# A change to a kernel

A Trainium2 kernel in Tile for eight cores. Each change is traced through the code before it is run; then its result is given, and at the end why.

## The inputs

From the reference program:

~~~python
D_MODEL = 1024
BATCH = 1
SEQ = 512
DEPTH = 2
CHUNK = 64
ROPE_THETA = 10000.0
EPS = 1e-6
NEG = -1e30
N_BRANCH = 3
A_HEADS = 8
A_KV_HEADS = 2
A_HEAD_DIM = 64
A_WINDOW = 128
A_WIN_CHUNKS = A_WINDOW // CHUNK
A_WIDTH = A_HEADS * A_HEAD_DIM
A_KV_WIDTH = A_KV_HEADS * A_HEAD_DIM
B_HEADS = 4
B_KEY_DIM = 64
B_VAL_DIM = 128
B_GATE_RANK = 16
B_GATE_TAU = 16.0
B_KW = B_HEADS * B_KEY_DIM
B_WIDTH = B_HEADS * B_VAL_DIM
C_HEADS = 8
C_Q_RANK = 256
C_KV_RANK = 128
C_NOPE = 64
C_ROPE = 32
C_V = 64
C_WIDTH = C_HEADS * C_V
Q_BLOCK = 128
IN_SIZES = (
    A_WIDTH, A_KV_WIDTH, A_KV_WIDTH, A_WIDTH,
    B_KW, B_KW, B_WIDTH, B_GATE_RANK, B_WIDTH,
    C_Q_RANK, C_KV_RANK, C_ROPE, C_WIDTH,
    N_BRANCH * D_MODEL,
)
IN_WIDTH = sum(IN_SIZES)
kernel_name = "hybrid_swa_gla_mla_gated_merge"
_drawn_inputs = setup_float32
def setup_float32(seed: int = 0) -> dict:
    key = jax.random.key(0)
    ks = jax.random.split(key, 18)
    f32 = jnp.float32
    def nrm(k, shape, scale):
        return jax.random.normal(k, shape, f32) * scale
    return {
        "x": nrm(ks[0], (BATCH, SEQ, D_MODEL), 1.0),
        "norm_g": 1.0 + nrm(ks[1], (DEPTH, D_MODEL), 0.02),
        "w_in": nrm(ks[2], (DEPTH, D_MODEL, IN_WIDTH), D_MODEL ** -0.5),
        "a_sinks": nrm(ks[3], (DEPTH, A_HEADS), 0.5),
        "w_oa": nrm(ks[4], (DEPTH, A_WIDTH, D_MODEL), A_WIDTH ** -0.5),
        "w_alpha": nrm(ks[5], (DEPTH, B_GATE_RANK, B_KW), B_GATE_RANK ** -0.5),
        "b_alpha": nrm(ks[6], (DEPTH, B_KW), 0.1),
        "b_head_g": 1.0 + nrm(ks[7], (DEPTH, B_VAL_DIM), 0.02),
        "w_ob": nrm(ks[8], (DEPTH, B_WIDTH, D_MODEL), B_WIDTH ** -0.5),
        "cq_g": 1.0 + nrm(ks[9], (DEPTH, C_Q_RANK), 0.02),
        "w_uq": nrm(ks[10], (DEPTH, C_Q_RANK, C_HEADS * (C_NOPE + C_ROPE)), C_Q_RANK ** -0.5),
        "ckv_g": 1.0 + nrm(ks[11], (DEPTH, C_KV_RANK), 0.02),
        "w_ukv": nrm(ks[12], (DEPTH, C_KV_RANK, C_HEADS * (C_NOPE + C_V)), C_KV_RANK ** -0.5),
        "w_oc": nrm(ks[13], (DEPTH, C_WIDTH, D_MODEL), C_WIDTH ** -0.5),
        "w_out": nrm(ks[14], (DEPTH, D_MODEL, D_MODEL), D_MODEL ** -0.5),
        "final_g": 1.0 + nrm(ks[15], (D_MODEL,), 0.02),
    }
def setup_float32(seed=0):
    import zlib
    import numpy as np
    out = dict(_drawn_inputs(seed))
    spreads = {}
    factors = {'norm_g': 2.807,
     'a_sinks': 64.0,
     'b_alpha': 2.679,
     'b_head_g': 6.168,
     'cq_g': 8.0,
     'ckv_g': 8.0,
     'final_g': 8.214}
    for name, (base, spread) in spreads.items():
        noise = np.random.default_rng([zlib.crc32(name.encode()), seed]).standard_normal(out[name].shape)
        drawn = base * np.exp(spread * noise) if base else spread * noise
        out[name] = __import__('jax').numpy.asarray(drawn.astype(out[name].dtype))
    for name, factor in factors.items():
        out[name] = (out[name] * factor).astype(out[name].dtype)
    return out
def setup_inputs():
    return {k: jnp.asarray(v).astype(jnp.bfloat16) for k, v in setup_float32(0).items()}
~~~

## The kernel

This version passes the check below. Parts that the changes do not touch are left out, as marked.

~~~python
import numpy as np
from einops import rearrange as _er
from concourse import mybir, bass
F32 = mybir.dt.float32
F16 = mybir.dt.float16
BF = mybir.dt.bfloat16
ACT = mybir.ActivationFunctionType
ALU = mybir.AluOpType
AX = mybir.AxisListType
GROUPS = [list(range(8))]
EPS = 1e-6
SEQ, DM, L = 512, 1024, 2
O_QA, O_KA, O_VA, O_GA = 0, 512, 640, 768
O_QB, O_KB, O_VB, O_AB, O_GB = 1280, 1536, 1792, 2304, 2320
O_CL, O_GC, O_MG = 2832, 3248, 3760
SC_A = 64.0 ** -0.5
SC_C = 96.0 ** -0.5
def input_shard_spec():
    ax = ("core_a", "core_b", "hbm")
    return {
        "x": (None, ax, None),
        "w_oa": (None, None, ax),
        "w_ob": (None, None, ax),
        "w_oc": (None, None, ax),
        "w_out": (None, None, ax),
    }
def _tables():
    pos = np.arange(SEQ, dtype=np.float32)
    def ang(dim):
        inv = np.float32(10000.0) ** (-np.arange(0, dim, 2, dtype=np.float32) / np.float32(dim))
        return pos[:, None] * inv[None, :].astype(np.float32)
# ... lines 32 to 63 left out
    return cmat, cs_a, tc_rows, kr_rows, msk, sel.reshape(1024, 512)
class _K:
    pass
class View:
    def __init__(s, tile, idx, chain):
        s.tile, s.idx, s.chain = tile, idx, chain
    @property
    def shape(s):
        return s.idx.shape
    def __getitem__(s, i):
        return View(s.tile, s.idx[i], s.chain + (("__getitem__", (i,), {}),))
    def rearrange(s, p, **kw):
        return View(s.tile, _er(s.idx, p, **kw), s.chain + (("rearrange", (p,), kw),))
    def unsqueeze(s, d):
        return View(s.tile, np.expand_dims(s.idx, d), s.chain + (("unsqueeze", (d,), {}),))
    def broadcast_to(s, sh):
        return View(s.tile, np.broadcast_to(s.idx, tuple(sh)), s.chain + (("broadcast_to", (sh,), {}),))
    def mask(s):
        m = np.zeros(s.tile.cells, bool)
        m[s.idx[::16].ravel()] = True
        return m
    def real(s):
        r = s.tile.get()
        for name, a, kw in s.chain:
            r = getattr(r, name)(*a, **kw)
        return r
class LTile(View):
    def __init__(s, shape, dt, name, pool=None, tag=None, real=None, ready=0.0):
        f = int(np.prod(shape[1:]))
        idx = ((np.arange(shape[0]) // 32)[:, None] * f + np.arange(f)[None, :]).reshape(shape)
        View.__init__(s, s, idx, ())
        s.cells = ((shape[0] - 1) // 32 + 1) * f
        s.dims, s.dt, s.name, s.pool, s.tag, s.ready = shape, dt, name, pool, tag, ready
        s.obj, s.log, s.ops, s.bank = real, [], [], None
    def get(s):
        if s.obj is None:
            tag = f"bank{s.bank}" if s.pool.psum else s.tag
            s.obj = s.pool.p.tile(s.dims, s.dt, name=s.name, tag=tag)
        return s.obj
def _real(a):
    return a.real() if isinstance(a, View) else a
class Op:
    def __init__(s, eng, fn, reads, writes, cost):
        s.eng, s.fn, s.reads, s.writes, s.cost = eng, fn, reads, writes, cost
        s.deps, s.succ, s.tbl, s.lat, s.tail = set(), [], None, None, 0.0
def _dsize(dt):
    return 4 if dt == F32 else 2
def _cost(eng, meth, out, ins_, kw):
    n = int(np.prod(out.shape[1:]))
    if eng == "PE":
        n = int(np.prod(out.shape[1:]))
        c = max(0.07, n * 0.00055)
        return c * (3 if any(_dsize(v.tile.dt) == 4 for v in ins_) else 1)
    src = max([n] + [int(np.prod(v.shape[1:])) for v in ins_])
    if eng == "ACT":
        return 0.052 + src / 1200.0 + (0.09 if kw.get("accum_out") is not None else 0.0)
    if eng == "DVE":
        slow = any(_dsize(v.tile.dt) == 4 for v in ins_ + [out] if int(np.prod(v.shape[1:])) > 1)
        if meth == "reciprocal":
            return 0.1
        if slow:
            return 0.07 + src / 960.0
        return 0.07 + src / (960.0 if meth == "scalar_tensor_tensor" else 1920.0)
    if meth == "tensor_tensor" and kw.get("_pow"):
        return 0.35 + 0.16 * n
    return 0.12 + src / 520.0
LTile.pool_psum = property(lambda s: s.pool is not None and s.pool.psum)
LAT = 0.2
class _Pool:
    def __init__(s, p, psum):
        s.p, s.psum = p, psum
class _Eng:
    def __init__(s, g, eng, real):
        s.g, s.eng, s.real_eng = g, eng, real
    def __getattr__(s, meth):
        def call(*a, **kw):
            out = a[0] if a else kw["out"]
            writes = [out] + ([kw["accum_out"]] if kw.get("accum_out") is not None else [])
            reads = [v for v in list(a[1:]) + [kw[x] for x in kw if x not in ("out", "accum_out")] if isinstance(v, View)]
            ckw = dict(kw)
            if any(v is ALU.pow for v in a):
                ckw["_pow"] = True
            cost = _cost(s.eng, meth, out, reads, ckw)
            def fn():
                getattr(s.real_eng, meth)(*[_real(v) for v in a], **{x: _real(kw[x]) for x in kw})
            op = Op(s.eng, fn, reads, writes, cost)
            f = [v for v in a if v in (ACT.Softplus, ACT.Exp, ACT.Tanh)] if s.eng == "ACT" else []
            op.tbl = ("sp" if f[0] == ACT.Softplus else "exp") if f else None
            s.g.add(op)
        return call
class Graph:
    def __init__(g, tc, sb, ps):
        g.tc, g.nc = tc, tc.nc
        g.sb, g.pp = _Pool(sb, False), _Pool(ps, True)
        g.ops, g.tags = [], {}
        g.vector = _Eng(g, "DVE", g.nc.vector)
        g.scalar = _Eng(g, "ACT", g.nc.scalar)
        g.tensor = _Eng(g, "PE", g.nc.tensor)
        g.gpsimd = _Eng(g, "POOL", g.nc.gpsimd)
        g.loads, g.iters = [], 30
    def wrap(g, tile, shape, dt, name, ready=0.0):
        return LTile(shape, dt, name, real=tile, ready=ready)
    def tile(g, shape, dt, name, tag=None):
        t = LTile(shape, dt, name, pool=g.sb, tag=tag or name)
        g.tags.setdefault(t.tag, []).append(t)
        return t
    def ps(g, shape, dt=F32, name="ps"):
        return LTile(shape, dt, name, pool=g.pp)
    def add(g, op):
        op.i = len(g.ops)
        g.ops.append(op)
        op.ready0 = 0.0
        for kind, views in (("r", op.reads), ("w", op.writes)):
            for v in views:
                t = v.tile
                op.ready0 = max(op.ready0, t.ready)
                if t.obj is None and op not in t.ops:
                    t.ops.append(op)
                m = v.mask()
                for o, om, ok in t.log:
                    if o is not op and (kind == "w" or ok == "w") and (m & om).any():
                        op.deps.add(o)
        if op.eng == "PE":
            t = op.writes[0].tile
            if getattr(t, "last_pe", None) is not None:
                op.deps.add(t.last_pe)
            t.last_pe = op
        for kind, views in (("r", op.reads), ("w", op.writes)):
            for v in views:
                v.tile.log.append((op, v.mask(), kind))
    def send(g, dst, src, name, after=(), **pat):
        n = int(np.prod(src.shape)) * _dsize(src.tile.dt)
        a2a = "rearrange" in pat
        seg = n // src.shape[0] // (8 if a2a else 1)
        bts = n if a2a else 8 * n
        cost = bts / 360e3 * (2 if seg < 512 else 1)
        def fn():
            d = dst.real()
            with g.tc.collective(replica_groups=GROUPS, shared_outs=[d], sems=1, stream=name) as cc:
                c = cc.remote_dma_broadcast_einops(d, src.real(), remote_sem=cc.sems[0], **pat)
                cc.wait_inc(cc.sems[0], c, acquire=[d])
        trig = Op("POOL", fn, [src], [dst], 0.1)
        g.add(trig)
        trig.deps.update(after)
        op = Op("DMA", lambda: None, [], [dst], cost)
        op.lat = 0.4
        g.add(op)
        return trig
    def load(g, dst, src):
        n = int(np.prod(dst.shape))
        last = int(dst.shape[-1])
        if last == int(dst.tile.dims[-1]):
            last = n // int(dst.shape[0])
        b = _dsize(dst.tile.dt)
        op = Op("DMA", lambda: g.nc.sync.dma_start(out=dst.real(), in_=src), [], [dst], n * b / 360e3 * (2 if last * b < 512 else 1))
        op.lat = 0.9
        g.add(op)
        if g.loads:
            op.deps.add(g.loads[-1])
        g.loads.append(op)
        op.ready0 = 1.2 + 0.37 * len(g.loads)
    def store(g, dst, src):
        op = Op("SP", lambda: g.nc.sync.dma_start(out=dst, in_=src.real()), [src], [], 0.8)
        op.tail = 2.0
        g.add(op)
    def forward(g):
        for o in g.ops:
            o.left = len(o.deps)
            o.rt = o.ready0
        for t in g.ptiles:
            t.remaining = len(t.ops)
            t.bank = None
        free, tbl = dict.fromkeys(("PE", "ACT", "DVE", "POOL", "DMA", "SP"), 0.0), None
        bank_free = [0.0] * 8
        bank_owner = [None] * 8
        avail = [o for o in g.ops if o.left == 0]
        mk = 0.0
        count = 0
        while avail:
            best = None
            open_banks = [bank_free[b] for b in range(8) if bank_owner[b] is None]
            bmin = min(open_banks) if open_banks else None
            for o in avail:
                st = o.rt
                f = free[o.eng]
                if f > st:
                    st = f
                if o.ptile is not None and o.ptile.bank is None:
                    if bmin is None:
# ... lines 253 to 279 left out
            for x in o.succ:
                r = end + _lat(o, x)
                if r > x.rt:
                    x.rt = r
                x.left -= 1
                if x.left == 0:
                    avail.append(x)
        assert count == len(g.ops)
        return mk
    def backward(g):
        for o in g.ops:
            o.left = len(o.succ)
            o.rt = o.tail
        free = dict.fromkeys(("PE", "ACT", "DVE", "POOL", "DMA", "SP"), 0.0)
        avail = [o for o in g.ops if o.left == 0]
        while avail:
            best = None
            for o in avail:
                st = max(o.rt, free[o.eng])
                key = (int(st / 0.03), -o.end, -o.i)
                if best is None or key < best[0]:
                    best = (key, o, st)
            _, o, st = best
            o.pr = st + o.cost
            free[o.eng] = o.pr
            avail.remove(o)
            for d in o.deps:
                d.rt = max(d.rt, o.pr + _lat(d, o))
                d.left -= 1
                if d.left == 0:
                    avail.append(d)
    def save(g, mk):
        g.best = mk
        for o in g.ops:
            o.keep = (o.st, o.end, o.pr)
        for t in g.ptiles:
            t.keep = t.bank
    def emit(g):
        ops = g.ops
        for tag, ts in g.tags.items():
            for a, b in zip(ts, ts[1:]):
                for o in b.ops:
                    o.deps.update(x for x in a.ops if x is not o)
        for o in ops:
            o.deps = {d for d in o.deps if d.i < o.i}
            for d in o.deps:
                d.succ.append(o)
        g.ptiles = []
        for o in ops:
            o.ptile = next((v.tile for v in o.writes if v.tile.pool_psum), None)
            o.pall = {v.tile for v in o.reads + o.writes if v.tile.pool_psum}
            for t in o.pall:
                if t not in g.ptiles:
                    g.ptiles.append(t)
        for o in reversed(ops):
            o.pr = o.cost + max([o.tail] + [x.pr + _lat(o, x) for x in o.succ])
        g.best = None
        rng = np.random.default_rng(7)
        for it in range(g.iters):
            mk = g.forward()
            if mk is not None and (g.best is None or mk < g.best):
                g.save(mk)
            if mk is None or it % 5 == 4:
                z = rng.standard_normal(len(ops)) * 0.6
                for o, e in zip(ops, z):
                    o.pr = o.keep[2] + e
            else:
                g.backward()
        for o in ops:
            o.st, o.end, o.pr = o.keep
        for t in g.ptiles:
            t.bank = t.keep
        done = set()
        for o in sorted(ops, key=lambda o: (o.st, o.i)):
            assert all(d in done for d in o.deps)
            done.add(o)
            o.fn()
def _lat(a, b):
    if a.lat is not None:
        return 0.0 if b.eng == "DMA" else a.lat
    if a.eng == "POOL" and b.eng == "DMA" and a.cost == 0.1:
        return 0.7
    if b.eng == "DMA":
        return 0.3
    if a.eng == b.eng:
        return {"PE": 0.0, "ACT": 0.05, "DVE": 0.1, "POOL": 0.05}.get(a.eng, 0.0)
    return LAT
def kernel(tc, ins, outs):
    nc = tc.nc
    k = _K()
    k.tc, k.nc, k.ins, k.outs = tc, nc, ins, outs
    pid = nc.sync.partition_id()
    k.pid = pid
# ... lines 373 to 378 left out
    d_sel = nc.inline_tensor(sel, name="c_sel")
    with (
        tc.sbuf_pool(name="cst", bufs=1) as cst,
        tc.sbuf_pool(name="wts", bufs=1) as wts,
        tc.sbuf_pool(name="act", bufs=1) as act,
        tc.sbuf_pool(name="tmp", bufs=2) as tmp,
        tc.psum_pool(name="psum", bufs=1) as psp,
    ):
        g = k.g = Graph(tc, act, psp)
# ... lines 388 to 390 left out
        def const(shape, dt, name, ready=2.0):
            t = cst.tile(shape, dt, name=name)
            return g.wrap(t, shape, dt, name, ready)
        def setup(shape, dt, name, val):
            v = const(shape, dt, name, 3.0)
            nc.gpsimd.memset(v.real(), val)
            return v
        k.nc = g
        W = [_K() for _ in range(L)]
        k.cm = const([128, 386], F16, "cm", 2.8)
        nc.scalar.dma_start(out=k.cm.real(), in_=d_cmat[:, :])
        k.xo_rows = const([128, 1024], BF, "xo_rows")
        k.vecs = const([22, 128], BF, "vecs")
# ... lines 404 to 435 left out
        k.msk = const([2, 512], BF, "msk")
        g.gpsimd.tensor_copy(k.msk[:], k.mskf[:])
        k.ident = k.cm[:, 0:128]
        E = mybir.EngineType
        k.idb = g.tile([128, 128], BF, "idb")
        g.vector.tensor_copy(k.idb[:], k.ident)
        k.idf = g.tile([128, 128], F32, "idf")
        g.vector.tensor_copy(k.idf[:], k.ident)
        k.dup = g.tile([64, 128], F32, "dup")
        k.stk = g.tile([128, 64], F32, "stk")
        for h in range(2):
            g.gpsimd.tensor_copy(k.dup[:, 64 * h:64 * h + 64], k.cm[0:64, 0:64])
            r = slice(64 * h, 64 * h + 64)
            g.gpsimd.tensor_copy(k.stk[r, :], k.cm[r, 64 * h:64 * h + 64])
        Layer(k, W, 0).run()
        k.sel = const([128, 4, 128], F32, "sel")
# ... lines 452 to 463 left out
        Layer(k, W, 1).run()
        with tc.manual_schedule(engines={E.PE, E.Activation, E.DVE, E.Pool}):
            g.emit()
def wsrc(k, l, off, n):
    return k.ins["w_in"][l, :, off:off + n].rearrange("(k p) c -> p k c", p=128)
def wdyn(k, l, off, n):
    return k.ins["w_in"][l, :, bass.ds(off, n)].rearrange("(k p) c -> p k c", p=128)
def wtile(k, shape, name, tag=None):
    return k.g.tile(shape, BF, name, tag)
def load_clat(k, W, l):
    w = W[l]
    w.cl = wtile(k, [128, 8, 416], f"wcl{l}", "wcl")
    src = wsrc(k, l, O_CL, 416)
    for h in range(2):
        k.g.load(w.cl[:, 4 * h:4 * h + 4, :], src[:, 4 * h:4 * h + 4, :])
def load_tm(k, W, l):
    w, ld, pid = W[l], k.g.load, k.pid
    w.tm = wtile(k, [128, 8, 272], f"wtm{l}", "wtm")
    h, s = pid // 2, pid % 2
    ld(w.tm[:, :, 256:272], wsrc(k, l, O_AB, 16))
    ld(w.tm[:, :, 0:64], wdyn(k, l, O_KB + h * 64, 64))
    ld(w.tm[:, :, 64:128], wdyn(k, l, O_VA + (pid // 4) * 64, 64))
    ld(w.tm[:, :, 128:192], wdyn(k, l, O_VB + h * 128 + (1 - s) * 64, 64))
    ld(w.tm[:, :, 192:256], wdyn(k, l, O_VB + pid * 64, 64))
    w.wal = wtile(k, [17, 64], f"wal{l}")
    ld(w.wal[0:16, :], k.ins["w_alpha"][l, :, bass.ds(h * 64, 64)])
    ld(w.wal[16:17, :], k.ins["b_alpha"][l:l + 1, bass.ds(h * 64, 64)])
def load_fm(k, W, l, t):
    w, ld, pid = W[l], k.g.load, k.pid
    if not hasattr(w, "fm"):
        w.fm = [None] * 3
    w.fm[t] = wtile(k, [128, 8, 128], f"wfm{l}{t}", f"wfm{t}")
    a, b = [
        (O_QA + pid * 64, O_KA + (pid // 4) * 64),
        (O_GA + pid * 64, O_GB + pid * 64),
        (O_QB + (pid // 2) * 64, O_GC + pid * 64),
    ][t]
    ld(w.fm[t][:, :, 0:64], wdyn(k, l, a, 64))
    ld(w.fm[t][:, :, 64:128], wdyn(k, l, b, 64))
def load_c(k, W, l):
    w, nc, ld, pid = W[l], k.nc, k.g.load, k.pid
    w.uq = wtile(k, [128, 2, 128], f"wuq{l}")
    ld(w.uq[:, :, 0:96], k.ins["w_uq"][l, :, bass.ds(pid * 96, 96)].rearrange("(k p) c -> p k c", p=128))
    nc.gpsimd.tensor_copy(w.uq[:, :, 96:112], w.uq[:, :, 80:96])
    nc.gpsimd.tensor_copy(w.uq[:, :, 112:128], w.uq[:, :, 64:80])
    w.ukv = wtile(k, [128, 128], f"wukv{l}")
    ld(w.ukv[:], k.ins["w_ukv"][l, :, bass.ds(pid * 128, 128)])
    w.sink = wtile(k, [128, 1], f"sink{l}")
    ld(w.sink[:], k.ins["a_sinks"][l:l + 1, bass.ds(pid, 1)].broadcast_to([128, 1]))
    w.sinkf = k.g.tile([128, 2], F32, f"sinkf{l}")
    nc.gpsimd.tensor_copy(w.sinkf[:, 0:1], w.sink[:])
    nc.gpsimd.tensor_scalar(w.sinkf[:, 1:2], w.sink[:], -1.0, 0.0, ALU.mult, ALU.add)
def load_mg(k, W, l):
    w, ld, pid = W[l], k.g.load, k.pid
    w.mg = wtile(k, [128, 3, 8, 128], f"wmg{l}")
    for b in range(3):
        ld(w.mg[:, b], wdyn(k, l, O_MG + b * 1024 + pid * 128, 128))
def load_o(k, W, l):
    w, ld = W[l], k.g.load
    w.o = []
    for n in ("w_oa", "w_ob", "w_oc"):
        t = wtile(k, [128, 4, 128], f"{n}{l}")
        ld(t[:], k.ins[n][l].rearrange("(q b) c -> q b c", b=4))
        w.o.append(t)
def load_out(k, W, l):
    w = W[l]
    w.out = wtile(k, [128, 8, 128], f"wout{l}")
    k.g.load(w.out[:], k.ins["w_out"][l].rearrange("(q b) c -> q b c", b=8))
def prsq(k, out, src, n):
    k.nc.gpsimd.tensor_tensor(out, src, k.nh[0:src.shape[0], 0:n], ALU.pow)
class Layer:
    def __init__(s, k, W, l):
        s.k, s.w, s.l, s.nc, s.ps = k, W[l], l, k.nc, k.ps
        s.mgi = 0
        s.m = []
    def t(s, shape, dt, name, tag=None):
        return s.k.g.tile(shape, dt, name, tag)
    def first(s):
        k, nc = s.k, s.nc
        s.rstd = s.t([128, 2], F32, "rstd_own")
        ss = s.t([128, 4], F32, "ss_own")
        junk = s.t([128, 1024], BF, "junk_own")
        s.own = s.t([128, 8, 128], F16, "xo16")
        tt = s.t([128, 8, 64], F32, "xog")
        xs = s.t([128, 8, 64], BF, "xs")
        hs = s.t([128, 64, 8], F16, "hs")
        px = s.ps([128, 8, 64], BF, "px")
        pv = s.ps([128, 22], BF, "pv")
        pn = s.ps([128, 8, 64], F32, "pn")
        nc.scalar.activation(junk[:, 0:512], k.xo_rows[:, 0:512], ACT.Square, scale=1.0 / 32.0, accum_out=ss[:, 0:1])
        nc.vector.scalar_tensor_tensor(
            junk[:, 512:1024], k.xo_rows[:, 512:1024], 1.0 / 1024.0, k.xo_rows[:, 512:1024], ALU.mult, ALU.mult,
            accum_out=ss[:, 1:2],
        )
        nc.tensor.transpose(pv[:], k.vecs[:], k.idb[0:22, 0:22])
        for j in range(8):
            nc.tensor.transpose(px[:, j, :], k.xo_rows[0:64, j * 128:(j + 1) * 128], k.idb[0:64, 0:64])
        nc.vector.tensor_scalar(ss[:, 2:3], ss[:, 0:1], ss[:, 1:2], EPS, ALU.add, ALU.add)
        prsq(k, s.rstd[:, 0:1], ss[:, 2:3], 1)
        k.vt = s.t([128, 22], F32, "vt")
        nc.vector.tensor_copy(k.vt[:], pv[:])
        g = k.vt[:, 0:8].unsqueeze(2).broadcast_to([128, 8, 64])
        nc.vector.tensor_tensor(tt[:], px[:], g, ALU.mult)
        nc.scalar.copy(s.own[:, :, 0:64], tt[:])
        dg = s.t([64, 64], F16, "dg64")
        nc.vector.tensor_scalar(dg[:], k.cm[0:64, 0:64], s.rstd[0:64, 0:1], None, ALU.mult)
        for j in range(8):
            nc.tensor.matmul(pn[:, j, :], k.xo_rows[0:64, j * 128:(j + 1) * 128], dg[:], start=True, stop=True)
        hv = hs[:].rearrange("p t j -> p j t")
        nc.vector.tensor_tensor(hv, pn[:], g, ALU.mult)
        s.hT = s.t([128, 512, 8], F16, "hT")
        k.xT = s.t([128, 512], BF, "xT")
        nc.scalar.copy(xs[:], px[:])
        nc.vector.tensor_tensor(s.own[:, :, 64:128], tt[:], s.own[:, :, 0:64], ALU.subtract)
        k.g.send(s.hT[:].rearrange("p t j -> p (t j)"), hs[:].rearrange("p t j -> p (t j)"), "h", repeat="R p f -> S p (R f)")
        k.g.send(k.xT[:], xs[:].rearrange("p j t -> p (j t)"), "xT", rearrange="R p (S f) -> S p (R f)")
        k.lg = s.t([128, 2, 3], F32, "lg")
        nc.gpsimd.tensor_copy(k.lg[:, :, 0:2], k.vt[:, 16:20].rearrange("p (l k) -> p l k", l=2))
        nc.gpsimd.tensor_copy(k.lg[:, :, 2:3], k.vt[:, 20:22].unsqueeze(2))
        pv2 = s.ps([128, 32], BF, "pv2")
        nc.tensor.transpose(pv2[:], k.vecs2[:], k.idb[0:32, 0:32])
        k.vt2 = s.t([128, 32], F32, "vt2")
        nc.vector.tensor_copy(k.vt2[:], pv2[:])
        k.bg = s.t([128, 2], F32, "bg")
        nc.gpsimd.tensor_copy(k.bg[64:128, :], k.vt2[64:128, 0:2])
        nc.gpsimd.tensor_tensor(s.rstd[:, 1:2], s.rstd[:, 0:1], s.rstd[:, 0:1], ALU.mult)
    def rt1(s):
        k, nc = s.k, s.nc
        v = s.t([128, 8], F32, "rtv")
        s.rt = s.t([128, 4], F32, "rtok")
        nc.vector.tensor_reduce(v[:, 0:4], k.ssg[:].rearrange("p r i -> p i r"), AX.X, ALU.add)
        nc.vector.tensor_scalar(v[:, 4:8], v[:, 0:4], 1.0, EPS, ALU.mult, ALU.add)
        prsq(k, s.rt[:], v[:, 4:8], 4)
    def rt2(s):
        k, nc = s.k, s.nc
        p = s.ps([128, 1], F32, "pro")
        for i in range(4):
            nc.tensor.matmul(p[:], k.sel[:, i, :], s.rt[:, i:i + 1], start=i == 0, stop=i == 3)
        s.rstd = s.t([128, 2], F32, "rstd_own")
        nc.vector.tensor_copy(s.rstd[:, 0:1], p[:])
        nc.vector.tensor_tensor(s.rstd[:, 1:2], s.rstd[:, 0:1], s.rstd[:, 0:1], ALU.mult)
    def rt3(s):
        k, nc = s.k, s.nc
        dg = s.t([128, 4, 128], F16, "rdg", "odg")
        p = s.ps([128, 512], F32, "prb")
        s.rbc = s.t([128, 512], F16, "rbc")
        for i in range(4):
            if i % 2:
                nc.vector.tensor_scalar(dg[:, i, :], k.ident, s.rt[:, i:i + 1], None, ALU.mult)
            else:
                nc.scalar.activation(dg[:, i, :], k.ident, ACT.Copy, scale=s.rt[:, i:i + 1])
        for i in range(4):
            nc.tensor.matmul(p[:, 128 * i:128 * i + 128], k.ones[:], dg[:, i, :], start=True, stop=True)
        nc.scalar.copy(s.rbc[:], p[:])
        s.hT = s.t([128, 8, 512], F16, "hT1", "hT")
        for j in range(8):
            e = nc.gpsimd if j >= 6 else nc.vector
            e.tensor_tensor(
                s.hT[:, j, :].rearrange("p (h t) -> p h t", h=2), k.xg_all[:, :, j, :],
                s.rbc[:].rearrange("p (h t) -> p h t", h=2), ALU.mult,
            )
    def clat_mm(s):
        s.pcl = s.ps([128, 416], F32, "pcl")
        for j in range(8):
            s.nc.tensor.matmul(s.pcl[:], s.own[:, j, :], s.w.cl[:, j, :], start=j == 0, stop=j == 7)
    def clat_norm(s):
        k, nc, p, lat = s.k, s.nc, s.pcl, s.k.latf
# ... lines 631 to 639 left out
        nc.tensor.matmul(pv[:], k.dup[:], sq[:], start=True, stop=True)
        nc.vector.tensor_scalar(var[:], pv[:], s.rstd[:, 1:2], EPS, ALU.mult, ALU.add)
        prsq(k, f[:], var[:], 2)
        kc = s.t([128, 32], F32, "krc")
        kx = s.t([128, 32], F32, "krx")
        nc.gpsimd.tensor_tensor(kc[:], krs[:], k.krt[:, 0:32], ALU.mult)
        nc.gpsimd.tensor_tensor(kx[:, 0:16], krs[:, 16:32], k.krt[:, 32:48], ALU.mult)
        nc.gpsimd.tensor_tensor(kx[:, 16:32], krs[:, 0:16], k.krt[:, 48:64], ALU.mult)
        nc.gpsimd.tensor_tensor(lat[:, 448:480], kc[:], kx[:], ALU.add)
        nc.gpsimd.tensor_tensor(lat[:, 480:512], kc[:], kx[:], ALU.add)
        s.ldg = s.t([128, 2, 64], F32, "ldg")
        for h in range(2):
# ... lines 652 to 670 left out
    def lhs(s, i, j):
        if s.l == 0:
            return s.hT[:, i * 128:(i + 1) * 128, j]
        return s.k.xg_all[:, i // 2, j, (i % 2) * 128:(i % 2) * 128 + 128]
    def mov(s, j):
        return s.hT[:, :, j] if s.l == 0 else s.hT[:, j, :]
    def tm_mm(s, i):
        k, nc, l = s.k, s.nc, s.l
        if i == 0:
            s.tm = s.t([128, 4, 272], F16, "tm")
            s.ptm = [None] * 4
        p = s.ptm[i] = s.ps([128, 272], F32, "ptm")
        for j in range(8):
            nc.tensor.matmul(p[:], s.lhs(i, j), s.w.tm[:, j, :], start=j == 0, stop=j == 7)
    def tm_ev(s, i):
        sc = 1.0 if s.l == 0 else s.rt[:, i:i + 1]
        s.nc.scalar.activation(s.tm[:, i, :], s.ptm[i][:], ACT.Copy, scale=sc)
    def fm(s, wt, name):
        p = s.ps([128, 512], F32, name)
        for j in range(8):
            s.nc.tensor.matmul(p[:], wt[:, j, :], s.mov(j), start=j == 0, stop=j == 7)
        return p
    def g_ab(s):
        k, nc = s.k, s.nc
        pa = s.ps([16, 512], F16, "pab")
        for i in range(4):
            nc.tensor.transpose(pa[:, i * 128:(i + 1) * 128], s.tm[:, i, 256:272], k.ident)
        nc.vector.tensor_copy(k.abT[0:16, :], pa[:])
    def g_z(s):
        k, nc = s.k, s.nc
        pz = s.ps([128, 256], F32, "pz")
        for i in range(4):
            nc.tensor.matmul(pz[:, i * 64:(i + 1) * 64], k.abT[:, i * 128:(i + 1) * 128], s.w.wal[:], start=True, stop=True)
        s.la = s.t([128, 256], F16, "la")
        nc.scalar.activation(s.la[:], pz[:], ACT.Softplus, scale=-1.0)
    def g_dec(s):
        k, nc = s.k, s.nc
        pd = s.ps([128, 264], F32, "pd")
        nc.tensor.matmul(pd[:, 0:256], k.cm[:, 256:384], s.la[:], start=True, stop=True)
        for i in range(4):
            nc.tensor.matmul(pd[0:64, 256 + 2 * i:258 + 2 * i], s.la[:, i * 64:(i + 1) * 64], k.cm[:, 384:386], start=True, stop=True)
        ex = s.t([128, 4, 64], F16, "ex")
        nc.scalar.activation(ex[:].rearrange("p a b -> p (a b)"), pd[:, 0:256], ACT.Exp, scale=-1.0 / 16.0)
        s.dec = s.t([64, 8], F32, "dec")
        nc.scalar.activation(s.dec[:], pd[0:64, 256:264], ACT.Exp, scale=-1.0 / 16.0)
        s.kd = s.t([128, 4, 64], F16, "kd")
        nc.vector.tensor_tensor(s.kd[:], s.tm[:, :, 0:64], ex[:], ALU.mult)
    def g_ds(s):
        s.pe = [s.ps([64, 4, 128], F32, "pds0"), s.ps([64, 4, 128], F32, "pds1")]
        s.st = s.t([64, 8, 128], F16, "st")
        for i in range(4):
            for h in range(2):
                r = slice(64 * h, 64 * h + 64)
                s.nc.tensor.matmul(s.pe[h][:, i, :], s.kd[r, i, :], s.tm[r, i, 128:256], start=True, stop=True)
    def g_scan(s, c0, c1):
        nc = s.nc
        for c in range(c0, c1):
            if c == 0:
                nc.vector.tensor_copy(s.st[:, 0, :], s.pe[0][:, 0, :])
            else:
                nc.vector.scalar_tensor_tensor(
                    s.st[:, c, :], s.st[:, c - 1, :], s.dec[:, c:c + 1], s.pe[c % 2][:, c // 2, :], ALU.mult, ALU.add
                )
    def g_q(s):
        s.qb = s.t([64, 512], F16, "qb")
        s.nc.scalar.copy(s.qb[:], s.pg1[0:64, :])
    def g_out(s):
        nc = s.nc
        po = s.ps([128, 4, 128], F32, "pob")
        for c in range(8):
            b = 64 * (c % 2)
            nc.tensor.matmul(po[b:b + 64, c // 2, :], s.qb[:, 64 * c:64 * c + 64], s.st[:, c, :], start=True, stop=True)
        junk = s.t([128, 128], BF, "gjunk")
        s.oss = s.t([128, 4], F32, "oss")
        for i in range(4):
            nc.scalar.activation(junk[:], po[:, i, :], ACT.Square, scale=0.125 * 128.0 ** -0.5, accum_out=s.oss[:, i:i + 1])
        s.ot = s.t([128, 4, 64], F16, "ot")
        nc.scalar.activation(s.ot[:], po[:, :, 64:128], ACT.Copy, scale=0.125)
    def g_ss(s):
        k, nc = s.k, s.nc
        var = s.t([128, 4], F32, "ovar")
        nc.vector.tensor_scalar(var[:], s.oss[:], 1.0, EPS, ALU.mult, ALU.add)
        s.ors = s.t([128, 4], F32, "ors")
        prsq(k, s.ors[:], var[:], 4)
    def g_y(s):
        k, nc = s.k, s.nc
        dg = s.t([128, 4, 128], F16, "odg")
        pb = s.ps([128, 512], F32, "pbc")
        for i in range(4):
            if i % 2:
                nc.vector.tensor_scalar(dg[:, i, :], k.ident, s.ors[:, i:i + 1], None, ALU.mult)
            else:
                nc.scalar.activation(dg[:, i, :], k.ident, ACT.Copy, scale=s.ors[:, i:i + 1])
        for i in range(4):
            nc.tensor.matmul(pb[64:128, 128 * i:128 * i + 128], s.ot[:, i, :], dg[:, i, :], start=True, stop=True)
        yb = s.t([128, 512], F16, "yb")
        nc.vector.scalar_tensor_tensor(
            yb[64:128], pb[64:128, :], k.bg[64:128, s.l:s.l + 1], s.sg0[64:128], ALU.mult, ALU.mult
        )
        s.ysb = s.send_ys(yb, 64, "b")
    def a_rope1(s):
        k, nc = s.k, s.nc
        s.mc = s.t([128, 512], F16, "mc")
        s.ms = s.t([128, 512], F16, "msn")
        qk = s.t([128, 512], F16, "qkraw")
        nc.scalar.copy(qk[:], s.pqk[:])
        nc.vector.tensor_tensor(s.mc[:], qk[:], k.csa[:, 0:512], ALU.mult)
        nc.gpsimd.tensor_tensor(s.ms[:], qk[:], k.csa[:, 512:1024], ALU.mult)
    def a_rope2(s):
        k, nc = s.k, s.nc
        s.qk = []
        for t in range(2):
            p = s.ps([64, 512], F32, "prot")
            nc.tensor.matmul(p[:], k.cm[:, 64 * t:64 * t + 64], s.mc[:], start=True, stop=False)
            nc.tensor.matmul(p[:], k.cm[:, 128 + 64 * t:192 + 64 * t], s.ms[:], start=False, stop=True)
            r = s.t([64, 512], F16, f"rope{t}")
            nc.scalar.activation(r[:], p[:], ACT.Copy, scale=SC_A if t == 0 else 1.0)
            s.qk.append(r)
    def a_s(s):
        k, nc = s.k, s.nc
        q, kk = s.qk
        s.pss = [s.ps([128, 2, 256], F32, "psa0"), s.ps([128, 2, 256], F32, "psa1")]
        for i in range(4):
            o = s.pss[i // 2][:, i % 2, :]
            m = k.msk[:, 320:512] if i == 0 else k.msk[:, 128:320]
            nc.tensor.matmul(o[:, 0:192], k.msk[:, 0:128], m, start=True, stop=False)
            if i == 0:
                nc.tensor.matmul(o[:, 64:192], q[:, 0:128], kk[:, 0:128], start=False, stop=True)
            else:
                nc.tensor.matmul(
                    o[:, 0:192], q[:, 128 * i:128 * i + 128], kk[:, 128 * i - 64:128 * i + 128], start=False, stop=True
                )
    def a_max(s):
        nc, w = s.nc, s.w
        s.nm = s.t([128, 4], F32, "anm")
        for t in range(2):
            nc.vector.tensor_reduce(s.nm[:, 2 * t:2 * t + 2], s.pss[t][:, :, 0:192], AX.X, ALU.max, negate=True)
        nc.vector.tensor_scalar(s.nm[:], s.nm[:], w.sinkf[:, 1:2], None, ALU.min)
    def a_exp(s):
        nc, w, P = s.nc, s.w, s.k.P
        es = s.t([128, 4], F32, "aes")
        den = s.t([128, 4], F32, "aden")
        for i in range(4):
            nc.scalar.activation(
                P[:, i, 64:256], s.pss[i // 2][:, i % 2, 0:192], ACT.Exp, bias=s.nm[:, i:i + 1], accum_out=den[:, i:i + 1]
            )
        nc.scalar.activation(es[:], s.nm[:], ACT.Exp, bias=w.sinkf[:, 0:1])
        s.es, s.den = es, den
    def a_diag(s):
        k, nc = s.k, s.nc
        nc.vector.tensor_tensor(s.den[:], s.den[:], s.es[:], ALU.add)
        rd = s.t([128, 4], F32, "ard")
        nc.vector.reciprocal(rd[:], s.den[:])
        s.adg = s.t([128, 4, 128], F16, "adg")
        for i in range(4):
            if i % 2:
                nc.vector.tensor_scalar(s.adg[:, i, :], k.ident, rd[:, i:i + 1], None, ALU.mult)
            else:
                nc.scalar.activation(s.adg[:, i, :], k.ident, ACT.Copy, scale=rd[:, i:i + 1])
    def a_pt(s):
        nc, P = s.nc, s.k.P
        ppt = [s.ps([128, 2, 256], F32, "ppa0"), s.ps([128, 2, 256], F32, "ppa1")]
        s.PT = s.t([128, 4, 256], F16, "aPT")
        for t in range(2):
            for i in (2 * t, 2 * t + 1):
                o = ppt[t]
                nc.tensor.matmul(o[:, i % 2, 0:128], P[:, i, 0:128], s.adg[:, i, :], start=True, stop=True)
                nc.tensor.matmul(o[:, i % 2, 128:256], P[:, i, 128:256], s.adg[:, i, :], start=True, stop=True)
            nc.scalar.copy(s.PT[:, 2 * t:2 * t + 2, :], ppt[t][:])
    def a_pv(s):
        nc = s.nc
        s.poa = s.ps([64, 512], F32, "poa")
        for i in range(4):
            o = s.poa[:, 128 * i:128 * i + 128]
            nc.tensor.matmul(o, s.tm[:, i, 64:128], s.PT[:, i, 128:256], start=True, stop=i == 0)
            if i:
                nc.tensor.matmul(o, s.tm[:, i - 1, 64:128], s.PT[:, i, 0:128], start=False, stop=True)
    def a_y(s):
        ya = s.t([64, 512], F16, "ya")
        s.nc.vector.tensor_tensor(ya[:], s.poa[:], s.sg0[0:64, :], ALU.mult)
        s.ysa = s.send_ys(ya, 0, "a")
    def gate_ab(s):
        nc, z = s.nc, s.pg0
        th = s.t([128, 512], F16, "thab")
        s.sg0 = s.t([128, 512], F16, "sgab")
        nc.scalar.activation(th[:], z[:], ACT.Tanh, scale=0.5)
        nc.vector.scalar_tensor_tensor(s.sg0[:], th[:], 1.0, z[:], ALU.add, ALU.mult)
    def gate_c(s):
        nc = s.nc
        z = s.pg1[64:128, :]
        th = s.t([128, 512], F16, "thc")
        s.sg1 = s.t([128, 512], F16, "sgc")
        nc.scalar.activation(th[64:128, :], z, ACT.Tanh, scale=0.5)
        nc.vector.scalar_tensor_tensor(s.sg1[64:128, :], th[64:128, :], 1.0, z, ALU.add, ALU.mult)
    def send_ys(s, y, base, name):
        dst = s.t([128, 4, 512], F16, f"ys{name}")
        s.k.g.send(dst[:], y[base:base + 64, :], "ys" + name, repeat="R (a b) f -> S (R a) b f", sizes={"b": 4})
        return dst
    def c_k(s):
        nc, lat, w = s.nc, s.lat, s.w
        pk = s.ps([64, 512], F32, "pk")
        for h in range(2):
            nc.tensor.matmul(pk[:], w.ukv[:, 0:64], lat[:, :, h, 128:192], start=h == 0, stop=h == 1)
        s.pk3 = pk[:].rearrange("p (r t) -> p r t", t=64)
    def c_q(s):
        k, nc, lat, w = s.k, s.nc, s.lat, s.w
        s.pq = s.ps([128, 512], F32, "pqc")
        n = 0
        for h in range(2):
            for t in range(2):
                nc.tensor.matmul(s.pq[:], w.uq[:, t, :], lat[:, :, h, 64 * t:64 * t + 64], start=n == 0, stop=n == 3)
                n += 1
        s.qf = s.t([128, 512], F32, "qf")
    def c_qk(s):
        k, nc = s.k, s.nc
        for h in range(2):
            c, r = slice(256 * h, 256 * h + 256), slice(4 * h, 4 * h + 4)
            nc.vector.tensor_tensor(s.qf[:, c], s.pq[:, c], k.tct[:, c], ALU.mult)
            nc.scalar.copy(s.kT[0:64, r, :], s.pk3[:, r])
    def c_v(s):
        nc, lat, w = s.nc, s.lat, s.w
        pv = s.ps([128, 4, 64], F32, "pvv")
        for r in range(8):
            b = 64 * (r % 2)
            for h in range(2):
                nc.tensor.matmul(pv[b:b + 64, r // 2, :], lat[:, r, h, 128:192], w.ukv[:, 64:128], start=h == 0, stop=h == 1)
        s.vc = s.t([128, 4, 64], F16, "vc")
        nc.scalar.copy(s.vc[:], pv[:])
# ... lines 899 to 913 left out
    def c_max(s, i):
        n = 128 * (i + 1)
        s.nc.vector.tensor_reduce(s.cnm[:, i:i + 1], s.sc[i][:, 0:n], AX.X, ALU.max, negate=True)
    def c_exp(s, i):
        n = 128 * (i + 1)
        s.nc.scalar.activation(
            s.cP[i][:, 0:n], s.sc[i][:, 0:n], ACT.Exp, bias=s.cnm[:, i:i + 1], accum_out=s.cden[:, i:i + 1]
        )
    def c_diag(s, i):
        nc = s.nc
        nc.vector.reciprocal(s.cden[:, 4 + i:5 + i], s.cden[:, i:i + 1])
        if i < 2:
            nc.vector.tensor_scalar(s.cdg[:, i, :], s.k.ident, s.cden[:, 4 + i:5 + i], None, ALU.mult)
        else:
            nc.scalar.activation(s.cdg[:, i, :], s.k.ident, ACT.Copy, scale=s.cden[:, 4 + i:5 + i])
    def c_pt(s, i, eng):
        nc = s.nc
        n = 128 * (i + 1)
        pt = s.ps([128, 512], F32, "ptc")
        for j in range(i + 1):
            nc.tensor.matmul(pt[:, 128 * j:128 * j + 128], s.cP[i][:, 128 * j:128 * j + 128], s.cdg[:, i, :], start=True, stop=True)
        if eng:
            nc.vector.tensor_copy(s.cPT[i][:, 0:n], pt[:, 0:n])
        else:
            nc.scalar.copy(s.cPT[i][:, 0:n], pt[:, 0:n])
    def c_pv(s, i):
        if i == 0:
            s.poc = [s.ps([128, 256], F32, "poc0"), None]
        if i == 2:
            s.poc[1] = s.ps([128, 256], F32, "poc1")
        o = s.poc[i // 2][64:128, 128 * (i % 2):128 * (i % 2) + 128]
        for j in range(i + 1):
            s.nc.tensor.matmul(o, s.vc[:, j, :], s.cPT[i][:, 128 * j:128 * j + 128], start=j == 0, stop=j == i)
    def c_y(s, h):
        yc = s.t([128, 256], F16, f"yc{h}")
        s.nc.vector.tensor_tensor(yc[64:128, :], s.poc[h][64:128, :], s.sg1[64:128, 256 * h:256 * h + 256], ALU.mult)
        s.k.g.send(s.ysc[:, h], yc[64:128, :], f"ysc{h}", repeat="R (a b) f -> S (R a) b f", sizes={"b": 4})
    def mg(s, n):
        for _ in range(n):
# ... lines 953 to 958 left out
            if j == 7:
                t = s.t([128, 512], F16, f"m{b}")
                s.nc.scalar.activation(t[:], s.pmg[:], ACT.Tanh, scale=0.5)
                s.m.append(t)
            s.mgi += 1
    def z_ab(s, b):
# ... lines 965 to 969 left out
        t = s.t([128, 512], F16, f"t{b}", f"t{b}")
        nc.vector.scalar_tensor_tensor(t[:], s.m[b][:], 1.0, p[:], ALU.add, ALU.mult)
        if b == 0:
            s.t0 = t
        else:
            s.t1 = s.t([128, 512], F16, "t01")
            nc.vector.tensor_tensor(s.t1[:], s.t0[:], t[:], ALU.add)
    def z_c(s, h):
        nc = s.nc
        hs = slice(256 * h, 256 * h + 256)
        p = s.ps([128, 256], F32, "pzc")
        for c in range(4):
            nc.tensor.matmul(p[:], s.w.o[2][:, c, :], s.ysc[:, h, c, :], start=c == 0, stop=c == 3)
        t = s.t([128, 256], F16, f"tc{h}")
        nc.vector.scalar_tensor_tensor(t[:], s.m[2][:, hs], 1.0, p[:], ALU.add, ALU.mult)
        y = s.t([128, 256], F16, f"y{h}")
        nc.vector.tensor_tensor(y[:], s.t1[:, hs], t[:], ALU.add)
        s.k.g.send(s.y_all[:, h], y[:], f"y{h}", repeat="R (a b) f -> S (R a) b f", sizes={"b": 8})
    def w_out(s, h):
        k, nc = s.k, s.nc
        hs = slice(256 * h, 256 * h + 256)
        p = s.ps([128, 256], F32, "pxn")
        for b in range(8):
            nc.tensor.matmul(p[:], s.w.out[:, b, :], s.y_all[:, h, b, :], start=b == 0, stop=b == 7)
        nc.vector.scalar_tensor_tensor(s.xn[:, hs], p[:], 0.25, k.xT[:, hs], ALU.mult, ALU.add)
        nc.scalar.activation(s.xg[:, hs], s.xn[:, hs], ACT.Copy, scale=k.vt2[:, 2:3])
        nc.scalar.activation(s.xsq[:, hs], s.xn[:, hs], ACT.Square, scale=1.0 / 32.0)
        nc.vector.scalar_tensor_tensor(s.xl[:, hs], s.xn[:, hs], k.vt2[:, 2:3], s.xg[:, hs], ALU.mult, ALU.subtract)
        for i in (2 * h, 2 * h + 1):
            nc.tensor.matmul(s.pxs[:, i:i + 1], s.xsq[:, 128 * i:128 * i + 128], k.onesb[:], start=True, stop=True)
        after = []
        if h == 1:
            ssr = s.t([128, 4], F32, "ssr")
            nc.vector.tensor_copy(ssr[:], s.pxs[:])
            for t, src in ((0, s.xg), (1, s.xl)):
                after.append(k.g.send(k.own[:, :, 64 * t:64 * t + 64], src[:], f"own{t}", rearrange="R p (S f) -> S p R f"))
            after.append(k.g.send(k.ssg[:], ssr[:], "ssg", repeat="R p f -> S p R f"))
        k.g.send(k.xg_all[:, h], s.xg[:, hs], f"xg{h}", after, repeat="R p f -> S p R f")
    def xtok(s):
        k, nc = s.k, s.nc
        pxt = s.ps([128, 512], F32, "pxt")
        for i in range(4):
            nc.tensor.transpose(pxt[:, 128 * i:128 * i + 128], k.xn[:, 128 * i:128 * i + 128], k.idf[:])
        k.xt = s.t([128, 4, 128], F32, "xtok")
        nc.scalar.copy(k.xt[:].rearrange("p a b -> p (a b)"), pxt[:])
    def fin_send(s, h):
        k, nc = s.k, s.nc
        p = s.ps([128, 2, 128], F32, "pxf")
        for i in range(2):
            for b in range(8):
                nc.tensor.matmul(p[:, i, :], s.y_all[:, h, b, 128 * i:128 * i + 128], s.w.out[:, b, :], start=b == 0, stop=b == 7)
        xf = s.t([128, 2, 128], F32, f"xf{h}")
        nc.vector.scalar_tensor_tensor(xf[:], p[:], 0.25, k.xt[:, 2 * h:2 * h + 2, :], ALU.mult, ALU.add)
        snd = s.t([128, 256], F16, f"snd{h}")
        ssv = s.t([128, 2], F32, f"ssv{h}")
        for i in range(2):
            junk = s.t([128, 128], BF, f"fj{i}")
            nc.scalar.activation(junk[:], xf[:, i, :], ACT.Square, scale=1.0 / 32.0, accum_out=ssv[:, i:i + 1])
        nc.vector.tensor_tensor(
            snd[:].rearrange("p (i c) -> p i c", i=2), xf[:], k.fg[:].unsqueeze(1).broadcast_to([128, 2, 128]), ALU.mult
        )
        o = k.g.send(s.fss[:, h], ssv[:], f"fss{h}", repeat="R p f -> S p R f")
        k.g.send(s.fin[:, h], snd[:], f"fin{h}", [o], repeat="R p f -> S p R f")
    def fin_out(s, h):
        k, nc = s.k, s.nc
        var = s.t([128, 4], F32, f"fvar{h}")
        rs = s.t([128, 2], F32, f"frs{h}")
        nc.vector.tensor_reduce(var[:, 0:2], s.fss[:, h].rearrange("p r i -> p i r"), AX.X, ALU.add)
        nc.vector.tensor_scalar(var[:, 2:4], var[:, 0:2], 1.0, EPS, ALU.mult, ALU.add)
        prsq(k, rs[:], var[:, 2:4], 2)
        for i in range(2):
            o = s.t([128, 8, 128], BF, f"fo{h}{i}", f"fo{i}")
            nc.vector.tensor_scalar(o[:], s.fin[:, h, :, 128 * i:128 * i + 128], rs[:, i:i + 1], None, ALU.mult)
            r = 256 * h + 128 * i
            k.g.store(k.outs[0][0][r:r + 128, :].rearrange("p (r c) -> p r c", r=8), o[:])
    def run(s):
        k, nc, l, w = s.k, s.nc, s.l, s.w
        if l == 0:
            s.first()
        else:
            s.own = k.own
        s.clat_mm()
        if l == 1:
            s.rt1()
        if l == 1:
            s.xtok()
        s.tm_mm(0)
        if l == 1:
            s.rt2()
        s.clat_norm()
        s.tm_mm(1)
        s.tm_ev(0)
        s.clat_send()
        s.tm_ev(1)
        s.tm_mm(2)
        if l == 1:
            s.rt3()
        s.tm_mm(3)
        s.tm_ev(2)
        s.tm_ev(3)
        s.pqk = s.fm(w.fm[0], "pqk")
        s.g_ab()
        s.a_rope1()
        s.g_z()
        s.pg0 = s.fm(w.fm[1], "pgab")
        s.a_rope2()
        s.g_dec()
        s.a_s()
        s.g_ds()
        s.c_q()
        s.c_k()
        s.c_qk()
        s.a_max()
        s.a_exp()
        s.c_s(0)
        s.c_s(1)
        s.c_max(0)
        s.c_exp(0)
# ... lines 1088 to 1098 left out
        s.c_diag(1)
        s.c_pt(0, 1)
        s.c_pt(1, 0)
        s.g_q()
        s.gate_c()
        s.ysc = s.t([128, 2, 4, 256], F16, "ysc")
        s.c_pv(0)
        s.c_pv(1)
        s.c_diag(2)
        s.c_diag(3)
        s.c_y(0)
        s.c_pt(2, 1)
        s.c_pt(3, 0)
        s.mg(4)
        s.c_pv(2)
        s.c_pv(3)
        s.c_y(1)
        s.a_diag()
        s.a_pt()
        s.gate_ab()
        s.a_pv()
        s.a_y()
        s.g_scan(0, 8)
        s.mg(4)
        s.g_out()
        s.mg(4)
        s.g_ss()
        s.mg(6)
        s.g_y()
        s.mg(6)
        s.z_ab(0)
        s.z_ab(1)
        s.y_all = s.t([128, 2, 8, 256], F16, "y_all")
        s.z_c(0)
        s.z_c(1)
        if l == 0:
            s.xn = k.xn = s.t([128, 512], F32, "xn")
            s.xg = s.t([128, 512], F16, "xg")
            s.xl = s.t([128, 512], F16, "xl")
            s.xsq = s.t([128, 512], BF, "xsq")
            k.own = s.t([128, 8, 128], F16, "xo16")
            k.ssg = s.t([128, 8, 4], F32, "ssg")
            s.pxs = s.ps([128, 4], F32, "pxs")
            k.xg_all = s.t([128, 2, 8, 256], F16, "xg_all")
            s.w_out(0)
            s.w_out(1)
        else:
            s.fin = s.t([128, 2, 8, 256], F16, "fin", "xg_all")
            s.fss = s.t([128, 2, 8, 2], F32, "fss")
            s.fin_send(0)
            s.fin_send(1)
            s.fin_out(0)
            s.fin_out(1)
~~~

## The check

Each version is built for the chip and then run in the instruction-level simulator with its race detector on. The run must end, and the outputs must be finite and agree with the reference within bounds. A version can fail by a data race, a semaphore race, a deadlock, NaN or inf, wrong values, a read of memory that it has not written, or a refusal by the build. The simulator fills memory that was never written with NaN and refuses most reads of bytes that still belong to an earlier tile. Tile gives a tile its slot at its first write; tiles of one tag take their slots in the order in which the code first writes them, while other ready work may be reordered; a deadlock over slots is found when the kernel is built.

## Change 1, to the kernel above

~~~diff
--- before.py
+++ after.py
@@ -160,7 +160,7 @@
         g.scalar = _Eng(g, "ACT", g.nc.scalar)
         g.tensor = _Eng(g, "PE", g.nc.tensor)
         g.gpsimd = _Eng(g, "POOL", g.nc.gpsimd)
-        g.loads, g.iters = [], 30
+        g.loads, g.groups, g.iters = [], [], 30
     def wrap(g, tile, shape, dt, name, ready=0.0):
         return LTile(shape, dt, name, real=tile, ready=ready)
     def tile(g, shape, dt, name, tag=None):
@@ -197,18 +197,38 @@
         seg = n // src.shape[0] // (8 if a2a else 1)
         bts = n if a2a else 8 * n
         cost = bts / 360e3 * (2 if seg < 512 else 1)
+        grp = g.groups[-1]
+        slot = len(grp.dsts)
+        grp.dsts.append(dst)
+        grp.sends.append(None)
         def fn():
-            d = dst.real()
-            with g.tc.collective(replica_groups=GROUPS, shared_outs=[d], sems=1, stream=name) as cc:
-                c = cc.remote_dma_broadcast_einops(d, src.real(), remote_sem=cc.sems[0], **pat)
-                cc.wait_inc(cc.sems[0], c, acquire=[d])
+            d, cc = dst.real(), grp.cc
+            c = cc.remote_dma_broadcast_einops(d, src.real(), remote_sem=cc.sems[slot], **pat)
+            cc.wait_inc(cc.sems[slot], c, acquire=[d])
+            grp.left -= 1
+            if grp.left == 0:
+                grp.cm.__exit__(None, None, None)
         trig = Op("POOL", fn, [src], [dst], 0.1)
         g.add(trig)
+        trig.deps.add(grp.op)
+        grp.sends[slot] = trig
         trig.deps.update(after)
         op = Op("DMA", lambda: None, [], [dst], cost)
         op.lat = 0.4
         g.add(op)
         return trig
+    def group(g, ready=0.0):
+        grp = _K()
+        grp.dsts, grp.sends = [], []
+        def fn():
+            outs = [d.real() for d in grp.dsts]
+            grp.left = len(outs)
+            grp.cm = g.tc.collective(replica_groups=GROUPS, shared_outs=outs, sems=len(outs))
+            grp.cc = grp.cm.__enter__()
+        grp.op = Op("POOL", fn, [], [], 0.1)
+        g.add(grp.op)
+        grp.op.ready0 = ready
+        g.groups.append(grp)
     def load(g, dst, src):
         n = int(np.prod(dst.shape))
         last = int(dst.shape[-1])
@@ -320,6 +340,14 @@
             for a, b in zip(ts, ts[1:]):
                 for o in b.ops:
                     o.deps.update(x for x in a.ops if x is not o)
+        for a, b in zip(g.groups, g.groups[1:]):
+            b.op.deps.update(x for x in a.sends)
+        for grp in g.groups:
+            for d in grp.dsts:
+                ts = g.tags[d.tile.tag]
+                n = ts.index(d.tile)
+                if n:
+                    grp.op.deps.update(ts[n - 1].ops)
         for o in ops:
             o.deps = {d for d in o.deps if d.i < o.i}
             for d in o.deps:
@@ -584,8 +612,6 @@
         nc.tensor.transpose(pv2[:], k.vecs2[:], k.idb[0:32, 0:32])
         k.vt2 = s.t([128, 32], F32, "vt2")
         nc.vector.tensor_copy(k.vt2[:], pv2[:])
-        k.bg = s.t([128, 2], F32, "bg")
-        nc.gpsimd.tensor_copy(k.bg[64:128, :], k.vt2[64:128, 0:2])
         nc.gpsimd.tensor_tensor(s.rstd[:, 1:2], s.rstd[:, 0:1], s.rstd[:, 0:1], ALU.mult)
     def rt1(s):
         k, nc = s.k, s.nc
@@ -765,7 +791,7 @@
             nc.tensor.matmul(pb[64:128, 128 * i:128 * i + 128], s.ot[:, i, :], dg[:, i, :], start=True, stop=True)
         yb = s.t([128, 512], F16, "yb")
         nc.vector.scalar_tensor_tensor(
-            yb[64:128], pb[64:128, :], k.bg[64:128, s.l:s.l + 1], s.sg0[64:128], ALU.mult, ALU.mult
+            yb[64:128], pb[64:128, :], k.vt2[64:128, s.l:s.l + 1], s.sg0[64:128], ALU.mult, ALU.mult
         )
         s.ysb = s.send_ys(yb, 64, "b")
     def a_rope1(s):
@@ -1044,6 +1070,7 @@
             k.g.store(k.outs[0][0][r:r + 128, :].rearrange("p (r c) -> p r c", r=8), o[:])
     def run(s):
         k, nc, l, w = s.k, s.nc, s.l, s.w
+        k.g.group()
         if l == 0:
             s.first()
         else:
@@ -1143,7 +1170,7 @@
             s.w_out(0)
             s.w_out(1)
         else:
-            s.fin = s.t([128, 2, 8, 256], F16, "fin", "xg_all")
+            s.fin = s.t([128, 2, 8, 256], F16, "fin")
             s.fss = s.t([128, 2, 8, 2], F32, "fss")
             s.fin_send(0)
             s.fin_send(1)
~~~

### Trace

1. The diff, hunk by hunk.
   - `Graph.__init__` gains `g.groups = []`.
   - `send`: the destination is appended to `g.groups[-1].dsts`. The trigger no longer opens its own `collective`; it uses `grp.cc` with `cc.sems[slot]`, and the last trigger emitted closes the context. The trigger depends on `grp.op`, and `stream=name` is gone.
   - New `group`: a Pool op with no reads and no writes, which opens one `collective` with `shared_outs=outs` and `sems=len(outs)`.
   - `emit`: each group op gets dependences on the previous group's sends and on the ops of the preceding tile of each destination's tag.
   - `first` loses `k.bg`, and `g_y` takes its scalar from `k.vt2[64:128, ...]`.
   - `run` calls `k.g.group()` first.
   - `fin` leaves tag `xg_all` for a tag of its own.

2. Is the `k.bg` removal safe? The copy wrote `k.bg[64:128, :]` from `k.vt2[64:128, 0:2]`, so column `s.l` holds the same F32 number in both. `k.vt2` is written whole, `[128, 32]`, by `nc.vector.tensor_copy(k.vt2[:], pv2[:])`, before any read by the dependence log. In `g_y` the operands `pb`, `sg0`, `vt2` and `yb` all start at partition 64, and only `pb` is a PSUM tensor. The operand is legal, and the values are the same.

3. Are semaphore slots mixed up between sends? At trace time `slot = len(grp.dsts)` is taken before the append, so slots run 0, 1, 2, and so on. In layer 0 `h` is slot 0 and `xT` is slot 1, and the `xg1` send comes last. `slot`, `grp` and `dst` are local to each `send` call, so each closure keeps its own. `grp.left` starts at `len(outs)`, which is final at emission because the whole kernel is traced first. Within a group every wait therefore has a semaphore of its own, and the context closes on the last emitted trigger whatever the order.

4. Can two groups overlap? `b.op.deps.update(x for x in a.sends)` puts the second group op behind all sends of layer 0. These have smaller `i`, so the later filter keeps them. `sends` holds no `None` by then, since each `send` fills its slot. The closing trigger of group 0 is emitted before group 1 opens.

5. What does the group op touch when it runs? `outs = [d.real() for d in grp.dsts]` resolves every destination of the layer. `get` calls `s.pool.p.tile(..., tag=tag)` for each unborn tile, and then all go to the collective as `shared_outs` at entry. Before the change one destination was handed over at its own send, when its predecessor in the tag was already finished through the trigger's `writes`. Now the handover of all is at the start of the layer, and the group op has empty `writes`, so the log gives it no dependences. The added loop in `emit`, `grp.op.deps.update(ts[n - 1].ops)`, exists to put the predecessor's accesses before that entry.

6. Does that loop cover layer 1? Its destinations include `ysa`, `ysb`, `ysc`, `y_all`, `fss` and `fin`. For `ysa` the tag list is layer 0's tile and then layer 1's, so n = 1 and the ops of layer 0's tile are added. All have `i` below the second group op, which is traced at the head of layer 1's `run`. `y_all` is alike: its predecessor's readers are the matmuls of `w_out` in layer 0. `fin` with the old tag would have had `xg_all` as predecessor, which layer 1 itself reads in `lhs` and `rt3`; its own tag removes that. `fss` and `fin` have n = 0. The latent destinations belong to `clat_send`, which is left out and not judged.

7. Does it cover layer 0? `hT` and `xT` have n = 0, and so have `ysa`, `ysb`, `ysc`, `y_all`, `ssg` and `xg_all`. One destination differs: the sends `own0` and `own1` in `w_out(1)` target `k.own = s.t([128, 8, 128], F16, "xo16")`. In `first` there stands `s.own = s.t([128, 8, 128], F16, "xo16")`. So tag `xo16` has the list [`s.own`, `k.own`], and the pool `act` has `bufs=1`: one slot of 8 * 128 * 2 = 2048 bytes per partition.

8. What dependence does the group op get for `k.own`? n = 1, so `ts[0].ops` is added: the `nc.scalar.copy` into `s.own[:, :, 0:64]`, the subtract into `s.own[:, :, 64:128]` and the eight matmuls of `clat_mm`. All are traced after `k.g.group()`, which is the first line of layer 0's `run`. Then `o.deps = {d for d in o.deps if d.i < o.i}` drops every one of them. The loop leaves the group op free of dependences for `xo16`.

9. When does the group op then run? It has `ready0 = 0.0`, no dependences and cost 0.1, so it can start at time 0 on the Pool queue. `s.own`'s first write reads `tt`, from `px`, from `k.xo_rows`, whose `ready` is 2.0. Part of `forward` is left out, but its ready times put the group op ahead of every `xo16` access; `emit` sorts by `o.st`. So `k.own` is created and handed to the collective before `s.own` exists.

10. Does handing over occupy the slot? Peers write remotely into the destination, so the entry has to give them a buffer that this core has freed and placed. The author's dependence loop and the moved `fin` both treat it so. Exactly how the collective entry allocates is the builder's, and the Trainium skill does not say. On that reading `k.own` holds the only `xo16` slot from time 0 until its last reader, `clat_mm` of layer 1.

11. Follow the cycle. `s.own`'s `nc.scalar.copy` needs the `xo16` slot. It is released only after layer 1's `clat_mm` reads `k.own`. Those reads need sends `own0` and `own1`, which need `w_out`, then `y_all`, then `z_c`, then the attention over the latents, then `clat_mm` of layer 0, which reads `s.own`. The chain closes on itself, on any schedule that enters the group first. The `xo16` order in `g.tags` (`b.ops` after `a.ops`) confirms that `k.own`'s sends wait for `s.own`'s readers, so nothing breaks the loop.

12. Could space fail first? `fin` adds 2 * 8 * 256 * 2 = 8192 bytes per partition. The total cannot be formed from the printed lines, and nothing points there.

13. Weighing. The vector operand, the slots of the semaphores and the group order close. The one open place is `k.own`, a second tile of `xo16` acquired before the first, with the intended dependences filtered away. The expected result is a circular wait over the one slot, found when the kernel is built. The remaining chance of passing rests on the entry not taking the slot until the actual remote write.

Verdict before the run: it deadlocks (chance of passing: 9 in 100).

### Result

The version deadlocked.

~~~text
concourse.bass_interp.DeadlockException: Deadlock detected!
Tile xo16_203 (needed by I-204, InstTensorCopy from kernel.py::148) is waiting for a slot of tag 'xo16' (without tag= or offset=, a tile's tag is its name) of pool 'act' (bufs=1); all of that tag's slots are held by xo16_148.
Tile wcl1_431 (needed by I-432, InstDMACopy from kernel.py::238) is waiting for a slot of tag 'wcl' of pool 'act' (bufs=1); all of that tag's slots are held by wcl0_177.
Tile wtm1_479 (needed by I-480, InstDMACopy from kernel.py::238) is waiting for a slot of tag 'wtm' of pool 'act' (bufs=1); all of that tag's slots are held by wtm0_219.
If the tiles on a line above must be live at the same time, raise bufs= for their tag or give some of them another tag.
Core 0, ins I-218, InstTensorTensor from kernel.py::148 deadlocked waiting for instruction I-204, InstTensorCopy from kernel.py::148 to complete in instruction I-218
Core 0, ins I-223, InstTensorTensor from kernel.py::148 deadlocked waiting for instruction I-218, InstTensorTensor from kernel.py::148 to start in instruction I-223
Core 0, ins I-232, InstMatmult from kernel.py::148 deadlocked waiting for instruction I-218,
~~~

## Trying a fix

Steps 7 to 11 found it: `xo16_148`, holding the slot, is `k.own`; `xo16_203`, needed by I-204, is `s.own`. The `wcl` and `wtm` waits follow from it. A repair can give the two tiles separate slots; a tag for `k.own` does, and no other printed destination has a same-layer predecessor.

~~~diff
--- before.py
+++ after.py
@@ -1164,5 +1164,5 @@
             s.xl = s.t([128, 512], F16, "xl")
             s.xsq = s.t([128, 512], BF, "xsq")
-            k.own = s.t([128, 8, 128], F16, "xo16")
+            k.own = s.t([128, 8, 128], F16, "own_all")
             k.ssg = s.t([128, 8, 4], F32, "ssg")
             s.pxs = s.ps([128, 4], F32, "pxs")
~~~

With a tag of its own `k.own` can be handed over at time 0, while `s.own` takes the `xo16` slot freely. The cost is 2048 bytes per partition on top of the 8192 of `fin`; the failing version already got past allocation, so space is a small risk. A larger one is a fault further on that the early stop hid: the opening of the second group, or the latent destinations in left-out lines. Chance of passing: 77 in 100.

The patched version passed the check.

The run confirms that ending the shared slot is enough and that 2048 more bytes per partition fit; the patched version was not run on a chip. The failing build stopped while ordering. The patch cures the fault for the check and adds no order. It gives up the reuse of one slot; renaming the tag in `first` would serve equally.

## Why change 1 failed

An entry that takes all its destinations at once takes their slots then. Where such a destination shares the one slot of its tag with an earlier tile, that tile must get the slot first, and its last use must not depend on the entry or on anything queued behind it. This comes from Tile giving a slot at the first write, and from `bufs=1`. Here the filter left the group op with no order after `s.own`, so `k.own` took the slot first. Before the change each send opened its own `collective`, and the tag's order in `emit` put `own0` and `own1` after the readers of `s.own`, so the slot was free.

On a chip. The build stops while the instructions are being ordered, so no program exists and nothing reaches a chip.

The trace in hindsight. The verdict before the run was right. Step 8 decided it, by running the filter `d.i < o.i` over the added dependences; steps 9 to 11 carried that to the cycle. The numbers hold on recount: 8 * 128 * 2 = 2048 bytes, 2 * 8 * 256 * 2 = 8192 bytes. Step 11's edge from `s.own`'s readers to `k.own`'s sends is real, since the filter keeps it, and the step rightly limits the cycle to "any schedule that enters the group first". Step 10 rested on a guess that entry takes the slot; the message settles it. Step 9 leaned on the partly left-out `forward`. Step 6 left the `clat_send` destinations unjudged; the patched version shows that they cause no failure in the check.

To carry over. When several sends are merged into one collective that takes all destinations at entry, list each destination's tag. Where it shares a slot with an earlier tile, check that the entry is really ordered after that tile's accesses, including any filter that discards dependences traced later, or give the destination a slot of its own.
